# A change to a kernel

A Trainium2 kernel in Tile for eight cores. Each change is traced through the code before it is run; then its result is given, and at the end why.

## The inputs

From the reference program:

~~~python
D_MODEL = 1024
BATCH = 1
SEQ = 1024
DEPTH = 2
CHUNK = 64
N_MIXERS = 2
N_S5 = (DEPTH + 1) // 2
N_GLA = DEPTH // 2
S5_GROUP = 16
S5_GROUPS = D_MODEL // S5_GROUP
S5_STATE = 64
DT_MIN = 1e-3
DT_MAX = 1e-1
GLA_HEADS = 4
GLA_QK = D_MODEL // 2
GLA_DK = GLA_QK // GLA_HEADS
GLA_DV = D_MODEL // GLA_HEADS
GLA_GATE_RANK = 16
GLA_GATE_TAU = 16.0
GLA_IN = 2 * GLA_QK + D_MODEL + GLA_GATE_RANK + D_MODEL
D_FF = 4 * D_MODEL
EPS = 1e-6
kernel_name = "chunk_causal_s5_gla_hybrid"
~~~

The reference program's inputs, by name, type and shape, before any split over the cores:

~~~text
x: bfloat16 [1, 1024, 1024]
c: bfloat16 [1, 1024]
w_ada: bfloat16 [2, 1024, 6144]
b_ada: bfloat16 [2, 6144]
norm_mix: bfloat16 [2, 1024]
norm_mlp: bfloat16 [2, 1024]
s5_a_re: bfloat16 [1, 64, 64]
s5_a_im: bfloat16 [1, 64, 64]
s5_log_dt: bfloat16 [1, 64]
s5_b_re: bfloat16 [1, 64, 64, 16]
s5_b_im: bfloat16 [1, 64, 64, 16]
s5_c_re: bfloat16 [1, 64, 16, 64]
s5_c_im: bfloat16 [1, 64, 16, 64]
s5_d: bfloat16 [1, 1024]
s5_w_glu: bfloat16 [1, 1024, 2048]
gla_w_in: bfloat16 [1, 1024, 3088]
gla_w_gate2: bfloat16 [1, 16, 512]
gla_b_gate: bfloat16 [1, 512]
gla_g_norm: bfloat16 [1, 1024]
gla_w_out: bfloat16 [1, 1024, 1024]
w_ff1: bfloat16 [2, 1024, 4096]
w_ff2: bfloat16 [2, 4096, 1024]
norm_final: bfloat16 [1024]
~~~

## The kernel

This version passes the check below.

~~~python
import math
from contextlib import ExitStack
import numpy as np
import concourse.bass as bass
import concourse.tile as tile
from concourse import mybir
from concourse.kernels.custom_comms.mesh import tile_mesh_allgather_device, tile_mesh_alltoall_device
_R8 = ("core_a", "core_b", "hbm")
ALL = [list(range(8))]
BF = mybir.dt.bfloat16
F32 = mybir.dt.float32
ACT = mybir.ActivationFunctionType
OP = mybir.AluOpType
ET = mybir.EngineType
EPS = 1e-6
MAGIC = 12582912.0
TWO_PI = 6.2831845
def input_shard_spec():
    return {
        "s5_a_re": (None, _R8, None),
        "s5_a_im": (None, _R8, None),
        "s5_log_dt": (None, _R8),
        "s5_b_re": (None, _R8, None, None),
        "s5_b_im": (None, _R8, None, None),
        "s5_c_re": (None, _R8, None, None),
        "s5_c_im": (None, _R8, None, None),
        "s5_d": (None, _R8),
    }
def _const_tables():
    ident = np.eye(128, dtype=np.float32)
    rep = np.zeros((128, 128), np.float32)
    for g in range(8):
        for h in range(16):
            for s in range(8):
                rep[g * 16 + h, s * 16 + h] = 1.0
    maskg = np.zeros((128, 8), np.float32)
    for ch in range(128):
        maskg[ch, ch // 16] = 1.0
    mc = np.zeros((128, 16), np.float32)
    ms = np.zeros((128, 8), np.float32)
    for t in range(128):
        mc[t, t // 8] = 1.0
        ms[t, t % 8] = 1.0
    pw = np.array([7, 6, 5, 4, 3, 2, 1, 0, 1, 2, 3, 4, 5, 6, 7, 8], np.float32)
    cidx = np.arange(128, dtype=np.float32)
    cst = np.concatenate(
        [ident, rep, maskg, np.tile(pw, (128, 1)), np.tile(cidx, (128, 1)), mc, ms], axis=1
    ).astype(np.float32)
    seg = np.zeros((128, 128), np.float32)
    for j in range(8):
        for r in range(j + 1, 8):
            for c in range(16):
                seg[j * 16 + c, r * 16 + c] = 1.0
    seg = np.concatenate([seg, seg.T], axis=1).astype(np.float32)
    pm = np.zeros((8, 8), np.float32)
    for p in range(8):
        pm[p, p] = 1.0
    return cst, pm, seg
def kernel(tc: tile.TileContext, ins: dict, outs: list) -> None:
    nc = tc.nc
    cst_np, pm_np, seg_np = _const_tables()
    CW = cst_np.shape[1]
    cst_d = nc.inline_tensor(cst_np, name="cst_table")
    seg_d = nc.inline_tensor(seg_np, name="seg_table")
    pm_d = nc.inline_tensor(pm_np, name="pm_table")
    out = outs[0]
    with (
        tc.sbuf_pool(name="wp", bufs=1) as wp,
        tc.sbuf_pool(name="sb", bufs=1) as sb,
        tc.psum_pool(name="ps", bufs=1) as ps,
        ExitStack() as ctx,
        ExitStack() as sched,
    ):
        pid = nc.partition_id()
        def W():
            return wp.tile([128, 4096], BF, name="wchunk", tag="W", bufs=12)
        def PA(name="pa"):
            return ps.tile([128, 512], F32, name=name, tag="A", bufs=6)
        def PT(name="pt"):
            return ps.tile([128, 1024], BF, name=name, tag="T", bufs=2)
        KEEP = {"cst", "identb", "pv", "neghalf", "half", "segt", "moda", "xtb", "junkA", "zr", "csb", "modo", "modm", "modo1", "modm1", "moda1", "mods", "nfb", "gnb", "wg2", "wglr"}
        sched.enter_context(tc.manual_schedule(engines={ET.PE, ET.SP, ET.DVE, ET.Activation, ET.Pool}))
        phase = [ctx.enter_context(tc.sbuf_pool(name="s5p", bufs=1))]
        def T(shape, dt, name, tag=None, bufs=1):
            keep = name in KEEP or (name[:2] in ("A_", "rv", "ss", "rs") and name not in ("rsx", "ssx", "rsx1", "sst"))
            return (sb if keep else phase[0]).tile(shape, dt, name=name, tag=tag or name, bufs=bufs)
        x = ins["x"]
        xv = x.rearrange("b (c s) d -> c (b s) d", s=8)
        cst = T([128, CW], F32, "cst")
        prow1 = T([9, 128], BF, "prow1")
        prow2 = T([56, 128], BF, "prow2")
        arow = T([8, 2, 2, 64], BF, "arow")
        dtb = T([128, 8], BF, "dtb")
        BB = T([128, 3, 8, 16], BF, "BB")
        Craw = T([128, 2, 64], BF, "Craw")
        xo = T([128, 8, 128], BF, "xo")
        xtb = T([128, 1024], BF, "xtb")
        pmb = T([128, 8], F32, "pmb")
        bre = ins["s5_b_re"][0].rearrange("g p h -> p g h")
        bim = ins["s5_b_im"][0].rearrange("g p h -> p g h")
        def dup(a):
            return a.unsqueeze(1).broadcast_to([8, 2, 64])
        nc.scalar.dma_start(arow[:, 0], dup(ins["s5_a_re"][0]))
        nc.sync.dma_start(prow1[0:8, :], ins["c"].rearrange("a (k p) -> (a k) p", p=128))
        nc.scalar.dma_start(arow[:, 1], dup(ins["s5_a_im"][0]))
        nc.sync.dma_start(prow1[8:9, :], ins["s5_d"][0:1, :])
        nc.scalar.dma_start(dtb[:], ins["s5_log_dt"][0:1, :].broadcast_to([128, 8]))
        nc.sync.dma_start(cst[:], cst_d[:, :])
        nc.scalar.dma_start(Craw[:, 0, :], ins["s5_c_re"][0].rearrange("g h p -> (g h) p"))
        nc.sync.dma_start(BB[0:64, 0], bre)
        nc.scalar.dma_start(Craw[:, 1, :], ins["s5_c_im"][0].rearrange("g h p -> (g h) p"))
        nc.sync.dma_start(BB[64:128, 0], bim)
        nc.sync.dma_start(BB[0:64, 1], bim)
        nc.sync.dma_start(BB[64:128, 1], bre)
        nc.sync.dma_start(xtb[:], x[0, bass.ds(pid * 128, 128), :])
        ident32 = cst[:, 0:128]
        rep32 = cst[:, 128:256]
        maskg = cst[:, 256:264]
        pw = cst[:, 264:280]
        cidx = cst[:, 280:408]
        maskc = cst[:, 408:424]
        masks = cst[:, 424:432]
        big_dmas = []
        def sync_dep(d, on, why):
            tc.add_manual_dep(
                d.ins, on.ins.name,
                mybir.DependencyInfo(mybir.DependencyClass.Sync, mybir.DependencyReason.DATA),
                reason=why,
            )
        def big_dma(dst, src, hold=None):
            half = dst.shape[1] // 2
            for sl in (slice(0, half), slice(half, 2 * half)):
                d = nc.sync.dma_start(dst[:, sl], src[:, sl])
                if hold is not None:
                    sync_dep(d, hold, "a message goes first")
                    hold = None
                if len(big_dmas) >= 3:
                    sync_dep(d, big_dmas[-3], "bounded loads in flight")
                big_dmas.append(d)
        wada = []
        for l in range(2):
            for kh in range(2):
                t = W()
                wada.append(t)
                big_dma(
                    t[:, 0:3072].rearrange("p (ko c) -> p ko c", ko=4),
                    ins["w_ada"][l, kh * 512 : kh * 512 + 512, bass.ds(pid * 768, 768)].rearrange(
                        "(ko p) c -> p ko c", p=128
                    ),
                )
            if l == 0:
                nc.sync.dma_start(xo[:], xv[:, :, bass.ds(pid * 128, 128)])
        def load_cols(w2d, c0, hold=None):
            t = W()
            big_dma(
                t[:].rearrange("p (ko c) -> p ko c", ko=8),
                w2d[:, c0 : c0 + 512].rearrange("(ko p) c -> p ko c", p=128),
                hold,
            )
            return t[:].rearrange("p (ko c) -> p ko c", ko=8)
        def load_rows(w2d, r0):
            t = W()
            big_dma(
                t[:].rearrange("p (ko c) -> p ko c", ko=4),
                w2d[r0 : r0 + 512, :].rearrange("(ko p) c -> p ko c", p=128),
            )
            return t[:].rearrange("p (ko c) -> p ko c", ko=4)
        nfb = T([128, 1024], BF, "nfb")
        gnb = T([128, 1024], BF, "gnb")
        wg2 = T([16, 512], BF, "wg2")
        wglr = T([128, 8, 16], BF, "wglr")
        nc.sync.dma_start(wglr[:], ins["gla_w_in"][0, :, 2048:2064].rearrange("(ko p) c -> p ko c", p=128))
        nc.sync.dma_start(wg2[:], ins["gla_w_gate2"][0])
        segt = T([128, 256], F32, "segt")
        nc.sync.dma_start(segt[:], seg_d[:, :])
        seg, segT = segt[:, 0:128], segt[:, 128:256]
        nc.sync.dma_start(gnb[:], ins["gla_g_norm"][0:1, :].broadcast_to([128, 1024]))
        nc.sync.dma_start(nfb[:], ins["norm_final"][:].unsqueeze(0).broadcast_to([128, 1024]))
        neghalf = T([128, 8], F32, "neghalf")
        nc.vector.memset(neghalf[:], -0.5)
        halfpi = T([128, 1], F32, "halfpi")
        nc.vector.memset(halfpi[:], math.pi / 2)
        half = T([128, 1], F32, "half")
        nc.vector.memset(half[:], 0.5)
        E = T([128, 8, 15, 16], BF, "E")
        zc = T([128, 8, 129], BF, "zc")
        zs = T([128, 8, 129], BF, "zs")
        nc.vector.memset(E[:, :, 8:15, :], 0.0)
        nc.vector.memset(zc[:, :, 0:1], 0.0)
        nc.vector.memset(zs[:, :, 0:1], 0.0)
        nc.gpsimd.dma_start(prow2[0:16, :], ins["norm_mix"].rearrange("a (k p) -> (a k) p", p=128))
        for l in range(2):
            nc.gpsimd.dma_start(
                prow2[44 + 6 * l : 50 + 6 * l, :],
                ins["b_ada"][l, bass.ds(pid * 768, 768)].rearrange("(k p) -> k p", p=128),
            )
        nc.gpsimd.dma_start(pmb[:], pm_d[bass.ds(pid, 1), :].broadcast_to([128, 8]))
        nc.gpsimd.dma_start(prow2[16:32, :], ins["norm_mlp"].rearrange("a (k p) -> (a k) p", p=128))
        nc.gpsimd.dma_start(prow2[32:40, :], ins["gla_g_norm"].rearrange("a (k p) -> (a k) p", p=128))
        nc.gpsimd.dma_start(prow2[40:44, :], ins["gla_b_gate"].rearrange("a (k p) -> (a k) p", p=128))
        identb = T([128, 128], BF, "identb")
        nc.vector.tensor_copy(identb[:], ident32)
        junkA = T([128, 1024], BF, "junkA")
        def rstd_of(dst, parts, width):
            v = T([128, width], F32, "rv", bufs=2)
            if len(parts) == 2:
                nc.gpsimd.tensor_scalar(v[:], parts[0], parts[1], EPS, OP.add, OP.add)
            else:
                nc.gpsimd.tensor_scalar(v[:], parts[0], EPS, None, OP.add)
            nc.gpsimd.tensor_tensor(dst, v[:], neghalf[:, 0:width], OP.pow)
        pta = PT("a_ps")
        for i in range(2):
            nc.tensor.transpose(pta[:, i * 8 : i * 8 + 8], arow[:, i].rearrange("g r n -> g (r n)"), identb[0:8, 0:8])
        nc.tensor.transpose(pta[:, 16:25], prow1[:], identb[0:9, 0:9])
        dt = T([128, 8], F32, "dt")
        nc.scalar.activation(dt[:], dtb[:], ACT.Exp)
        aa = T([128, 2, 8], F32, "aa")
        nc.vector.tensor_copy(aa[:].rearrange("p i g -> p (i g)"), pta[:, 0:16])
        ar, ai = aa[:, 0, :], aa[:, 1, :]
        ard = T([128, 8], F32, "ard")
        nc.vector.tensor_tensor(ard[:], ar, dt[:], OP.mult)
        g16 = [128, 8, 16]
        pexp = T(g16, F32, "pexp")
        nc.vector.tensor_tensor(pexp[:], ard[:].unsqueeze(2).broadcast_to(g16), pw.unsqueeze(1).broadcast_to(g16), OP.mult)
        mag = T(g16, F32, "mag")
        nc.scalar.activation(mag[:], pexp[:], ACT.Exp)
        trn = T([128, 8], F32, "trn")
        nc.vector.scalar_tensor_tensor(trn[:], ai, 1.0 / (2.0 * math.pi), dt[:], OP.mult, OP.mult)
        def reduce_turns(dst, src, rnd):
            nc.vector.tensor_scalar(rnd, src, MAGIC, MAGIC, OP.add, OP.subtract)
            nc.vector.tensor_tensor(dst, src, rnd, OP.subtract)
        rnd8 = T([128, 8], F32, "rnd8")
        t0 = T([128, 8], F32, "t0")
        reduce_turns(t0[:], trn[:], rnd8[:])
        ptn = T(g16, F32, "ptn")
        rnd16 = T(g16, F32, "rnd16")
        nc.vector.tensor_tensor(ptn[:], t0[:].unsqueeze(2).broadcast_to(g16), pw.unsqueeze(1).broadcast_to(g16), OP.mult)
        ptr = T(g16, F32, "ptr")
        reduce_turns(ptr[:], ptn[:], rnd16[:])
        pv1 = T([128, 9], F32, "pv1")
        nc.vector.tensor_copy(pv1[:], pta[:, 16:25])
        cth = T([128, 8], F32, "cth")
        nc.scalar.activation(cth[:], pv1[:, 0:8], ACT.Tanh, scale=0.5)
        pab = T(g16, F32, "pab")
        nc.scalar.activation(pab[:], ptr[:], ACT.Abs)
        psin = T(g16, F32, "psin")
        nc.scalar.activation(psin[:], ptr[:], ACT.Sin, scale=TWO_PI)
        pcos = T(g16, F32, "pcos")
        nc.scalar.activation(pcos[:], pab[:], ACT.Sin, scale=-TWO_PI, bias=halfpi[:])
        iv = T([128, 4, 8], F32, "iv")
        nc.gpsimd.tensor_tensor(iv[:, 0], ar, ar, OP.mult)
        nc.gpsimd.tensor_tensor(iv[:, 1], ai, ai, OP.mult)
        nc.gpsimd.tensor_tensor(iv[:, 0], iv[:, 0], iv[:, 1], OP.add)
        Cab = T([128, 2, 128], BF, "Cab")
        nc.gpsimd.tensor_copy(Cab[:, 0, 0:64], Craw[:, 0, :])
        nc.gpsimd.tensor_scalar(Cab[:, 0, 64:128], Craw[:, 1, :], -1.0, None, OP.mult)
        nc.gpsimd.tensor_scalar(Cab[:, 1, 0:64], Craw[:, 1, :], -1.0, None, OP.mult)
        nc.gpsimd.tensor_scalar(Cab[:, 1, 64:128], Craw[:, 0, :], -1.0, None, OP.mult)
        nc.gpsimd.tensor_scalar(BB[0:64, 1], BB[0:64, 1], -1.0, None, OP.mult)
        nc.gpsimd.tensor_scalar(BB[:, 2], BB[:, 0], -1.0, None, OP.mult)
        gc = [128, 8, 128]
        ctn = T(gc, F32, "ctn")
        nc.vector.tensor_tensor(
            ctn[:], ptr[:, :, 15:16].broadcast_to(gc), cidx.unsqueeze(1).broadcast_to(gc), OP.mult
        )
        nc.vector.reciprocal(iv[:, 0], iv[:, 0])
        nc.vector.tensor_tensor(iv[:, 1], ar, iv[:, 0], OP.mult)
        nc.vector.tensor_tensor(iv[:, 2], ai, iv[:, 0], OP.mult)
        nc.vector.tensor_scalar(iv[:, 3], iv[:, 2], -1.0, None, OP.mult)
        c2 = T([128, 8], F32, "c2")
        nc.vector.tensor_scalar(c2[:], cth[:], 1.0, 0.5, OP.add, OP.mult)
        cs32 = T([128, 8], F32, "cs32")
        csb = T([128, 8, 2], BF, "csb")
        nc.vector.tensor_tensor(cs32[:], c2[:], pv1[:, 0:8], OP.mult)
        nc.vector.tensor_copy(csb[:, :, 0], cs32[:])
        nc.vector.tensor_tensor(csb[:, :, 1], cs32[:], csb[:, :, 0], OP.subtract)
        crn = T(gc, F32, "crn")
        ctr = T(gc, F32, "ctr")
        nc.vector.tensor_scalar(crn[:], ctn[:], MAGIC, MAGIC, OP.add, OP.subtract)
        ptc = PT("c_ps")
        for i in range(2):
            nc.tensor.transpose(ptc[:, i * 128 : i * 128 + 128], Cab[:, i, :], identb[:])
        ptt = PT("prowT_ps")
        nc.tensor.transpose(ptt[:, 8:64], prow2[:], identb[0:56, 0:56])
        CC = T([128, 3, 8, 16], BF, "CC")
        nc.scalar.copy(CC[:, 0:2].rearrange("p i g h -> p (i g h)"), ptc[:, 0:256])
        nc.scalar.mul(CC[:, 2].rearrange("p g h -> p (g h)"), ptc[:, 0:128], -1.0)
        Cn = CC[:, 0]
        ssx = T([128, 1], F32, "ssx")
        nc.scalar.activation(junkA[:], xtb[:], ACT.Square, scale=1.0 / 32.0, accum_out=ssx[:])
        Lr = T(g16, F32, "Lr")
        nc.vector.tensor_tensor(Lr[:], mag[:], pcos[:], OP.mult)
        Li = T(g16, F32, "Li")
        nc.vector.tensor_tensor(Li[:], mag[:], psin[:], OP.mult)
        fm = T([128, 3, 8], F32, "fm")
        nc.vector.tensor_scalar(
            fm[:, 0:3:2, :], Lr[:, :, 8].unsqueeze(1).broadcast_to([128, 2, 8]), -1.0, None, OP.add
        )
        nc.vector.tensor_copy(fm[:, 1, :], Li[:, :, 8])
        f1 = T([128, 2, 8], F32, "f1")
        f2 = T([128, 2, 8], F32, "f2")
        ff = T([128, 2, 8], F32, "ff")
        nc.vector.tensor_tensor(f1[:], fm[:, 0:2], iv[:, 1:2, :].broadcast_to([128, 2, 8]), OP.mult)
        nc.vector.tensor_tensor(f2[:], fm[:, 1:3], iv[:, 2:4, :], OP.mult)
        nc.vector.tensor_tensor(ff[:], f1[:], f2[:], OP.add)
        b2 = [128, 2, 8, 16]
        Bb = T(b2, F32, "Bb")
        bt = T(b2, F32, "bt")
        nc.vector.tensor_tensor(Bb[:], BB[:, 0:2], ff[:, 0].unsqueeze(1).unsqueeze(3).broadcast_to(b2), OP.mult)
        nc.vector.tensor_tensor(bt[:], BB[:, 1:3], ff[:, 1].unsqueeze(1).unsqueeze(3).broadcast_to(b2), OP.mult)
        nc.vector.tensor_tensor(Bb[:], Bb[:], bt[:], OP.add)
        V = T([128, 8, 8, 16], BF, "V")
        Wm = T([128, 8, 8, 16], BF, "Wm")
        hb = [128, 4, 8, 16]
        def outer(eng, L, p0, M_, hf, name):
            gs = slice(hf * 4, hf * 4 + 4)
            o = T(hb, BF, name, bufs=2)
            eng.tensor_tensor(
                o[:], L[:, gs, p0 : p0 + 8].unsqueeze(3).broadcast_to(hb), M_[:, gs, :].unsqueeze(2).broadcast_to(hb), OP.mult
            )
            return o
        rsx1 = T([128, 1], F32, "rsx1")
        rstd_of(rsx1[:], [ssx[:]], 1)
        rmask = T([128, 16], F32, "rmask")
        nc.vector.tensor_scalar(rmask[:], maskc, rsx1[:], None, OP.mult)
        prm = PA("rm_ps")
        nc.tensor.matmul(prm[0:16, 0:8], rmask[:], masks, start=True, stop=True)
        rrow = T([16, 8], F32, "rrow")
        rsx = T([128, 8], F32, "rsx")
        e2 = [outer(nc.gpsimd, Li, 0, Bb[:, 1], hf, "e2") for hf in range(2)]
        e1 = [outer(nc.vector, Lr, 0, Bb[:, 0], hf, "e1") for hf in range(2)]
        nc.vector.tensor_copy(rrow[:], prm[0:16, 0:8])
        tile_mesh_allgather_device(tc, rsx[:], rrow[:], "R p f -> S (R p) f", replica_groups=ALL)
        nc.vector.tensor_tensor(E[:, 0:4, 0:8, :], e1[0][:], e2[0][:], OP.add)
        nc.vector.tensor_tensor(ctr[:], ctn[:], crn[:], OP.subtract)
        nc.vector.tensor_tensor(E[:, 4:8, 0:8, :], e1[1][:], e2[1][:], OP.add)
        pv = T([128, 64], F32, "pv")
        nc.vector.tensor_copy(pv[:, 8:64], ptt[:, 8:64])
        nsel = T([128, 8], F32, "nsel")
        nown = T([128, 1], F32, "nown")
        nc.vector.tensor_tensor(nsel[:], pv[:, 8:16], pmb[:], OP.mult)
        nc.vector.tensor_reduce(nown[:], nsel[:], mybir.AxisListType.X, OP.add)
        ownv = T([128, 3], F32, "ownv")
        nc.vector.tensor_copy(ownv[:, 2:3], pv1[:, 8:9])
        def mod_gemv(l):
            pmod = PA("mod_ps")
            for b in range(6):
                for ko in range(8):
                    wt = wada[l * 2 + ko // 4][:, 0:3072].rearrange("p (ko c) -> p ko c", ko=4)
                    nc.tensor.matmul(
                        pmod[:, 2 * b : 2 * b + 2],
                        wt[:, ko % 4, b * 128 : b * 128 + 128],
                        csb[:, ko, :],
                        start=(ko == 0),
                        stop=(ko == 7),
                    )
            return pmod
        pte = PT("e_ps")
        ptev = pte[:].rearrange("p (g c) -> p g c", g=8)
        ETt = T([128, 8, 192], BF, "ETt")
        pmod = mod_gemv(0)
        modo = T([128, 6], F32, "modo")
        nc.vector.tensor_tensor(modo[:], pmod[:, 0:12:2], pv[:, 52:58], OP.add)
        nc.vector.tensor_tensor(modo[:], pmod[:, 1:12:2], modo[:], OP.add)
        pmt = PA("modT_ps")
        nc.tensor.transpose(pmt[0:6, 0:128], modo[:], ident32)
        modm = T([6, 128], F32, "modm")
        nc.vector.tensor_copy(modm[:], pmt[0:6, 0:128])
        nc.scalar.activation(crn[:], ctr[:], ACT.Abs)
        w1_, w2_ = [None, None], [None, None]
        w1_[0] = outer(nc.gpsimd, Lr, 8, CC[:, 1], 0, "w1")
        moda = T([48, 128], F32, "moda")
        tile_mesh_allgather_device(tc, moda[:], modm[:], "R p f -> S (R p) f", replica_groups=ALL)
        for hf in range(2):
            gs = slice(hf * 4, hf * 4 + 4)
            for g in range(hf * 4, hf * 4 + 4):
                nc.tensor.transpose(ptev[:, g], E[:, g, 0:8, :].rearrange("p j h -> p (j h)"), identb[:])
            ett = nc.scalar.copy(ETt[:, gs, 0:128], ptev[:, gs])
            nc.vector.tensor_scalar(ETt[:, gs, 128:192], ptev[:, gs, 0:64], -1.0, None, OP.mult)
        xn = T([128, 8, 8, 16], BF, "xn")
        for s in range(8):
            xos = xo[:, s, :].rearrange("p (g h) -> p g h", g=8)
            if s % 4 == 3:
                nc.scalar.mul(xn[:, :, s, :], xos, rsx[:, s : s + 1])
            else:
                nc.vector.tensor_scalar(xn[:, :, s, :], xos, rsx[:, s : s + 1], None, OP.mult)
        sinT = T(gc, BF, "sinT")
        nc.scalar.activation(sinT[:], ctr[:], ACT.Sin, scale=TWO_PI)
        cosT = T(gc, BF, "cosT")
        nc.scalar.activation(cosT[:], crn[:], ACT.Sin, scale=-TWO_PI, bias=halfpi[:])
        M = T([128, 8, 128], BF, "M")
        for hf in range(2):
            pm = PA("m_ps")
            for gg in range(4):
                g = hf * 4 + gg
                for t in range(8):
                    o = gg * 128 + t * 16
                    nc.tensor.matmul(
                        pm[:, o : o + 16],
                        E[:, g, 7 - t : 15 - t, :].rearrange("p j h -> p (j h)"),
                        Cn[:, g, :],
                        start=True,
                        stop=True,
                    )
            nc.scalar.copy(M[:, hf * 4 : hf * 4 + 4, :].rearrange("p g c -> p (g c)"), pm[:])
        ptu = PT("u_ps")
        ptu2 = PT("u_ps2")
        u = T([128, 8, 128], BF, "u")
        def usrc(g):
            return (ptu if g % 2 == 0 else ptu2)[:, g * 128 : g * 128 + 128]
        for g in range(8):
            nc.tensor.transpose(usrc(g), xn[:, g].rearrange("p s h -> p (s h)"), identb[:])
        v1 = [outer(nc.vector, Lr, 8, CC[:, 0], hf, "v1") for hf in range(2)]
        v2 = [outer(nc.vector, Li, 8, CC[:, 1], hf, "v2") for hf in range(2)]
        w2_[0] = outer(nc.gpsimd, Li, 8, CC[:, 2], 0, "w2")
        nc.gpsimd.tensor_tensor(Wm[:, 0:4], w1_[0][:], w2_[0][:], OP.add)
        w1_[1] = outer(nc.gpsimd, Lr, 8, CC[:, 1], 1, "w1")
        w2_[1] = outer(nc.gpsimd, Li, 8, CC[:, 2], 1, "w2")
        nc.gpsimd.tensor_tensor(Wm[:, 4:8], w1_[1][:], w2_[1][:], OP.add)
        for hf in range(2):
            nc.vector.tensor_tensor(V[:, hf * 4 : hf * 4 + 4], v1[hf][:], v2[hf][:], OP.add)
        pmo = PA("mods_ps")
        nc.tensor.transpose(pmo[:, 0:48], moda[:], ident32[0:48, 0:48])
        mods = T([128, 2, 8, 6], F32, "mods")
        mv = mods[:].rearrange("p l r b -> p l (r b)")
        def vec(l, v):
            return mv[:, l, v * 8 : v * 8 + 8]
        Asc = {}
        def make_scales(l):
            for nm, v, base in (("mix", 1, 8), ("mlp", 4, 24)):
                a = T([128, 8], F32, "A_%s%d" % (nm, l))
                nc.vector.scalar_tensor_tensor(
                    a[:], vec(l, v), 1.0, pv[:, base + 8 * l : base + 8 * l + 8], OP.add, OP.mult
                )
                Asc[nm, l] = a
        own = T([128, 2, 8], F32, "own")
        osel = T([128, 2], F32, "osel")
        nc.vector.tensor_tensor(
            own[:], pmo[:, 0:16].rearrange("p (v k) -> p v k", v=2), pmb[:].unsqueeze(1).broadcast_to([128, 2, 8]), OP.mult
        )
        nc.vector.tensor_reduce(osel[:], own[:], mybir.AxisListType.X, OP.add)
        nc.vector.scalar_tensor_tensor(ownv[:, 0:1], osel[:, 1:2], 1.0, nown[:], OP.add, OP.mult)
        nc.vector.tensor_copy(ownv[:, 1:2], osel[:, 0:1])
        dia = T([128, 3, 8], F32, "dia")
        d3 = [128, 3, 8]
        nc.vector.tensor_tensor(
            dia[:], maskg.unsqueeze(1).broadcast_to(d3), ownv[:].unsqueeze(2).broadcast_to(d3), OP.mult
        )
        prep = PA("rep_ps")
        nc.tensor.matmul(prep[:, 0:24], rep32, dia[:].rearrange("p v g -> p (v g)"), start=True, stop=True)
        gsd = T([128, 3, 8], F32, "gsd")
        nc.vector.tensor_copy(gsd[:].rearrange("p v g -> p (v g)"), prep[:, 0:24])
        Dd = T([128, 8, 128], BF, "Dd")
        nc.gpsimd.tensor_tensor(
            Dd[:], ident32.unsqueeze(1).broadcast_to(gc), gsd[:, 2, :].unsqueeze(2).broadcast_to(gc), OP.mult
        )
        for g in range(8):
            if g % 2 == 0:
                nc.vector.tensor_scalar(u[:, g, :], usrc(g), gsd[:, 0, g : g + 1], gsd[:, 1, g : g + 1], OP.mult, OP.add)
            else:
                nc.scalar.activation(
                    u[:, g, :], usrc(g), ACT.Identity, scale=gsd[:, 0, g : g + 1], bias=gsd[:, 1, g : g + 1]
                )
        nc.vector.tensor_copy(mods[:, 0], pmo[:, 0:48].rearrange("p (r b) -> p r b", r=8))
        z = T([128, 8, 128], BF, "z")
        zin = T([128, 8, 128], BF, "zin")
        zi2 = T([128, 8, 128], BF, "zi2")
        zt = T([128, 8, 8, 16], BF, "zt")
        pws = []
        for hf in range(2):
            pw1, pw2 = PA("w_ps"), PA("w2_ps")
            pws.append((pw1, pw2))
            for gg in range(4):
                g = hf * 4 + gg
                nc.tensor.matmul(pw1[:, gg * 128 : gg * 128 + 128], ETt[:, g, 0:128], u[:, g, :], start=True, stop=True)
                nc.tensor.matmul(pw2[:, gg * 128 : gg * 128 + 128], ETt[:, g, 64:192], u[:, g, :], start=True, stop=True)
        pmod1 = mod_gemv(1)
        def rotate_in(hf):
            gs = slice(hf * 4, hf * 4 + 4)
            p1, p2 = (p[:].rearrange("p (g c) -> p g c", g=4) for p in pws[hf])
            nc.vector.tensor_tensor(zin[:, gs, :], p1, cosT[:, gs, :], OP.mult)
            nc.vector.tensor_tensor(zi2[:, gs, :], p2, sinT[:, gs, :], OP.mult)
            nc.vector.tensor_tensor(zin[:, gs, :], zin[:, gs, :], zi2[:, gs, :], OP.add)
        def scan_out(hf, eng):
            gs = slice(hf * 4, hf * 4 + 4)
            for g in range(hf * 4, hf * 4 + 4):
                nc.vector.tensor_tensor_scan(
                    z[:, g, :], mag[:, g, 15:16].broadcast_to([128, 128]), zin[:, g, :], 0.0, OP.mult, OP.add
                )
            eng.tensor_tensor(zc[:, gs, 1:129], z[:, gs, :], cosT[:, gs, :], OP.mult)
            eng.tensor_tensor(zs[:, gs, 1:129], z[:, gs, :], sinT[:, gs, :], OP.mult)
        def y_out(hf):
            py = PA("y_ps")
            for gg in range(4):
                g = hf * 4 + gg
                o = py[:, gg * 128 : gg * 128 + 128]
                nc.tensor.matmul(o, u[:, g, :], Dd[:, g, :], start=True, stop=False)
                nc.tensor.matmul(o, u[:, g, :], M[:, g, :], start=False, stop=False)
                nc.tensor.matmul(o, zc[:, g, 0:128], V[:, g].rearrange("p t h -> p (t h)"), start=False, stop=False)
                nc.tensor.matmul(o, zs[:, g, 0:128], Wm[:, g].rearrange("p t h -> p (t h)"), start=False, stop=True)
            return nc.scalar.activation(
                zt[:, :, hf * 4 : hf * 4 + 4, :].rearrange("p t g h -> p g t h"),
                py[:].rearrange("p (g t h) -> p g t h", g=4, t=8),
                ACT.Gelu_apprx_tanh,
            )
        rotate_in(0)
        scan_out(0, nc.gpsimd)
        y_out(0)
        rotate_in(1)
        scan_out(1, nc.vector)
        gelu_out = y_out(1)
        make_scales(0)
        zr = T([128, 1024], BF, "zr")
        tile_mesh_alltoall_device(
            tc, zr[:], zt[:].rearrange("p t g h -> p (t g h)"), "R (S c) f -> S (R c) f", replica_groups=ALL
        )
        modo1 = T([128, 6], F32, "modo1")
        nc.vector.tensor_tensor(modo1[:], pmod1[:, 0:12:2], pv[:, 58:64], OP.add)
        nc.vector.tensor_tensor(modo1[:], pmod1[:, 1:12:2], modo1[:], OP.add)
        pmt1 = PA("modT_ps")
        nc.tensor.transpose(pmt1[0:6, 0:128], modo1[:], ident32)
        modm1 = T([6, 128], F32, "modm1")
        nc.vector.tensor_copy(modm1[:], pmt1[0:6, 0:128])
        moda1 = T([48, 128], F32, "moda1")
        tile_mesh_allgather_device(tc, moda1[:], modm1[:], "R p f -> S (R p) f", replica_groups=ALL)
        ctx.close()
        phase[0] = ctx.enter_context(tc.sbuf_pool(name="late", bufs=1, reuse_waits="tile"))
        nc.gpsimd.tensor_scalar(gnb[:], gnb[:], 0.5, None, OP.mult)
        h4 = [128, 4, 128]
        smask = T(h4, F32, "smask")
        nc.gpsimd.memset(smask[:], 1.0)
        nc.gpsimd.memset(smask[:, :, 0:1], 0.0)
        gbuf = T([128, 8192], BF, "gbuf", tag="oa")
        gcur = [0]
        def carve(shape, name):
            n = int(np.prod(shape[1:]))
            v = gbuf[:, gcur[0] : gcur[0] + n]
            gcur[0] += n
            if len(shape) == 3:
                v = v.rearrange("p (a b) -> p a b", a=shape[1])
            elif len(shape) == 4:
                v = v.rearrange("p (a b c) -> p a b c", a=shape[1], b=shape[2])
            return v
        scT = carve([128, 4, 128], "scT")
        nc.gpsimd.memset(scT[64:128, :, 0:64], 0.0)
        segb = T([128, 128], BF, "segb")
        nc.gpsimd.tensor_copy(segb[:], seg)
        gates = {}
        def make_gate(l, v, scale):
            g32 = T([128, 8], F32, "g32", bufs=2)
            gb = T([128, 2, 8], BF, "gb", bufs=2)
            nc.vector.tensor_scalar(g32[:], vec(l, v), scale, None, OP.mult)
            nc.vector.tensor_copy(gb[:, 0], g32[:])
            nc.vector.tensor_tensor(gb[:, 1], g32[:], gb[:, 0], OP.subtract)
            gt = T([128, 1024], F32, "gate%d%d" % (l, v))
            for n in range(2):
                pg = PA("gate_ps")
                for k in range(4):
                    kb = n * 4 + k
                    for i in range(2):
                        nc.tensor.matmul(
                            pg[:, k * 128 : k * 128 + 128], gb[:, i, kb : kb + 1].broadcast_to([128, 128]), identb[:],
                            start=(i == 0), stop=(i == 1),
                        )
                nc.scalar.copy(gt[:, n * 512 : n * 512 + 512], pg[:])
            gates[l, v] = gt
        zT = T([128, 8, 16, 8], BF, "zT")
        for hf in range(2):
            ptz = PT("z_ps")
            for t in range(4):
                o = (hf * 4 + t) * 128
                nc.tensor.transpose(ptz[:, t * 128 : t * 128 + 128], zr[:, o : o + 128], identb[:])
            zsrc = ptz[:, 0:512].rearrange("p (t r c) -> p r c t", t=4, r=8)
            zdst = zT[:, :, :, hf * 4 : hf * 4 + 4]
            if hf == 0:
                nc.vector.tensor_copy(zdst, zsrc)
            else:
                nc.scalar.copy(zdst, zsrc)
        PIECES = ((0, 512), (512, 256), (768, 256))
        xr = T([128, 1024], F32, "xr")
        wglu = ins["s5_w_glu"][0]
        zk = [zT[:, k].rearrange("p c t -> p (c t)") for k in range(8)]
        ssq = T([128, 4], F32, "ssq", bufs=2)
        def square_piece(i, ss):
            o, w = PIECES[i]
            nc.scalar.activation(
                junkA[:, o : o + w], xr[:, o : o + w], ACT.Square, scale=1.0 / 32.0, accum_out=ss[:, i : i + 1]
            )
        def glu_out(i, sg, pvl):
            o, w = PIECES[i]
            nc.vector.tensor_tensor(sg, sg, pvl, OP.mult)
            nc.vector.tensor_tensor(xr[:, o : o + w], sg, xtb[:, o : o + w], OP.add)
        sgs = []
        for n in range(2):
            ns = slice(n * 512, n * 512 + 512)
            wg = load_cols(wglu, 1024 + n * 512, ett if n == 0 else None)
            wv = load_cols(wglu, n * 512)
            pgt = PA("glu_g")
            for k in range(8):
                nc.tensor.matmul(pgt[:], zk[k], wg[:, k, :], start=(k == 0), stop=(k == 7))
            th = T([128, 512], F32, "glu_th", tag="f0", bufs=2)
            nc.scalar.activation(th[:], pgt[:], ACT.Tanh, scale=0.5)
            sg = T([128, 512], F32, "glu_sg", tag="f1", bufs=2)
            if n == 0:
                make_gate(0, 2, 0.5)
                nc.vector.scalar_tensor_tensor(sg[:], th[:], 1.0, gates[0, 2][:, ns], OP.add, OP.mult)
                pvl = PA("glu_v")
                for k in range(8):
                    nc.tensor.matmul(pvl[:], zk[k], wv[:, k, :], start=(k == 0), stop=(k == 7))
                glu_out(0, sg[:], pvl[:])
            else:
                nc.vector.scalar_tensor_tensor(sg[:], th[:], 1.0, gates[0, 2][:, ns], OP.add, OP.mult)
                square_piece(0, ssq)
                for i in (1, 2):
                    o = PIECES[i][0] - 512
                    pvl = PA("glu_v")
                    for k in range(8):
                        nc.tensor.matmul(pvl[:, 0:256], zk[k], wv[:, k, o : o + 256], start=(k == 0), stop=(k == 7))
                    glu_out(i, sg[:, o : o + 256], pvl[:, 0:256])
                    square_piece(i, ssq)
        def layer1_vectors():
            pmo1 = PA("mods_ps")
            nc.tensor.transpose(pmo1[:, 0:48], moda1[:], ident32[0:48, 0:48])
            nc.vector.tensor_copy(mods[:, 1], pmo1[:, 0:48].rearrange("p (r b) -> p r b", r=8))
            make_scales(1)
        def rstd_of_row(ss, tag):
            s01 = T([128, 1], F32, "s01", bufs=2)
            v = T([128, 1], F32, "rv1", bufs=2)
            rs = T([128, 1], F32, "rs_row", bufs=2)
            nc.vector.tensor_scalar(s01[:], ss[:, 0:1], ss[:, 1:2], EPS, OP.add, OP.add)
            nc.vector.tensor_tensor(v[:], ss[:, 2:3], s01[:], OP.add)
            nc.gpsimd.tensor_tensor(rs[:], v[:], neghalf[:, 0:1], OP.pow)
            return rs
        KO = (0, 5, 1, 6, 2, 7, 3, 4)
        def norm_T(l, nm, vsh, ss, filler=None):
            rs = rstd_of_row(ss, "%s%d" % (nm, l))
            if filler is not None:
                filler()
            hn = T([128, 640], BF, "hn")
            hn2 = T([128, 384], BF, "hn2")
            nc.vector.tensor_scalar(hn[:], xr[:, 0:640], rs[:], None, OP.mult)
            nc.scalar.mul(hn2[:], xr[:, 640:1024], rs[:])
            pts = [PT("h_ps"), PT("h_ps2")]
            for k in range(8):
                hk = hn[:, k * 128 : k * 128 + 128] if k < 5 else hn2[:, k * 128 - 640 : k * 128 - 512]
                nc.tensor.transpose(pts[k // 5][:, k * 128 : k * 128 + 128], hk, identb[:])
            hT = T([128, 8, 128], BF, "hT", bufs=2)
            A = Asc[nm, l]
            sh = vec(l, vsh)
            for k in range(8):
                src = pts[k // 5][:, k * 128 : k * 128 + 128]
                if k < 5:
                    nc.vector.tensor_scalar(hT[:, k, :], src, A[:, k : k + 1], sh[:, k : k + 1], OP.mult, OP.add)
                else:
                    nc.scalar.activation(hT[:, k, :], src, ACT.Identity, scale=A[:, k : k + 1], bias=sh[:, k : k + 1])
            return hT
        def residual_piece(py, i, gate, ss):
            o, w = PIECES[i]
            tt = T([128, 512], F32, "res_t", tag="f2", bufs=2)
            nc.vector.tensor_tensor(tt[:, 0:w], py, gate[:, o : o + w], OP.mult)
            nc.vector.tensor_tensor(xr[:, o : o + w], xr[:, o : o + w], tt[:, 0:w], OP.add)
            square_piece(i, ss)
        def mlp(l, ss, filler=None, holds={}, inside=None):
            hT = norm_T(l, "mlp", 3, ss, filler)
            w1 = ins["w_ff1"][l]
            w2 = ins["w_ff2"][l]
            aT = T([128, 32, 128], BF, "aT")
            for m in range(8):
                w1c = load_cols(w1, m * 512, holds.get(m))
                pa = PA("ff1")
                for mi in range(4):
                    for i, ko in enumerate(KO):
                        nc.tensor.matmul(
                            pa[:, mi * 128 : mi * 128 + 128], w1c[:, ko, mi * 128 : mi * 128 + 128], hT[:, ko, :],
                            start=(i == 0), stop=(i == 7),
                        )
                if m == 2 and inside is not None:
                    inside()
                rl = T([128, 512], F32, "relu", bufs=2)
                nc.scalar.activation(rl[:], pa[:], ACT.Relu)
                nc.vector.tensor_tensor(
                    aT[:, m * 4 : m * 4 + 4, :].rearrange("p a b -> p (a b)"), rl[:], rl[:], OP.mult
                )
            py = [PA("ff2")[:, 0:w] for _, w in PIECES]
            w2c = [load_rows(w2, kc * 512) for kc in range(8)]
            def mm(kk, i):
                o, w = PIECES[i]
                nc.tensor.matmul(
                    py[i], aT[:, kk, :], w2c[kk // 4][:, kk % 4, o : o + w], start=(kk == 0), stop=(kk == 31)
                )
            for kk in range(24):
                for i in range(3):
                    mm(kk, i)
            ss2 = T([128, 4], F32, "ssq", bufs=2)
            for i in range(3):
                for kk in range(24, 32):
                    mm(kk, i)
                residual_piece(py[i], i, gates[l, 5], ss2)
            return ss2
        def inside_mlp0():
            make_gate(0, 5, 1.0)
            layer1_vectors()
            make_gate(1, 2, 1.0)
            make_gate(1, 5, 1.0)
        ssq = mlp(0, ssq, None, {2: gelu_out}, inside_mlp0)
        win = ins["gla_w_in"][0]
        hT = norm_T(1, "mix", 0, ssq)
        pgl = ps.tile([128, 512], F32, name="glr_ps", tag="T", bufs=2)
        for i, ko in enumerate(KO):
            nc.tensor.matmul(pgl[0:16, 0:128], wglr[:, ko, :], hT[:, ko, :], start=(i == 0), stop=(i == 7))
        glrT = T([16, 128], BF, "glrT")
        nc.vector.tensor_copy(glrT[:], pgl[0:16, 0:128])
        def heads_T(p, w, heads):
            for h in heads:
                for ko in range(8):
                    nc.tensor.matmul(
                        p[:, h * 128 : h * 128 + 128], w[:, ko, h * 128 : h * 128 + 128], hT[:, ko, :],
                        start=(ko == 0), stop=(ko == 7),
                    )
        def tok_proj(p, c0, hold=None):
            w = load_cols(win, c0, hold)
            for ko in range(8):
                nc.tensor.matmul(p[:], hT[:, ko, :], w[:, ko, :], start=(ko == 0), stop=(ko == 7))
        wk = load_cols(win, 512)
        pk = PA("k_ps")
        pga = ps.tile([128, 512], F32, name="gate_pre", tag="T", bufs=2)
        for h in range(4):
            nc.tensor.matmul(pga[:, h * 128 : h * 128 + 128], wg2[:, h * 128 : h * 128 + 128], glrT[:], start=True, stop=True)
        zg = T(h4, F32, "zg", tag="f0", bufs=2)
        nc.vector.tensor_tensor(
            zg[:], pga[:].rearrange("p (h t) -> p h t", h=4), pv[:, 48:52].unsqueeze(2).broadcast_to(h4), OP.add
        )
        za = T(h4, F32, "za", tag="f1", bufs=2)
        zb = T(h4, F32, "zb", tag="f2", bufs=2)
        nc.scalar.activation(za[:], zg[:], ACT.Tanh, scale=0.5)
        nc.vector.scalar_tensor_tensor(zb[:], za[:], -1.0, za[:], OP.mult, OP.max)
        lnv = T(h4, F32, "lnv", tag="f1", bufs=2)
        nc.scalar.activation(lnv[:], zb[:], ACT.Ln, scale=0.5, bias=half[:])
        la = T(h4, F32, "la", tag="f2", bufs=2)
        nc.vector.scalar_tensor_tensor(la[:], zg[:], 0.0, lnv[:], OP.min, OP.add)
        gcs = T(h4, F32, "gcs", tag="f0", bufs=2)
        nc.vector.tensor_tensor_scan(
            gcs[:].rearrange("p h t -> p (h t)"), smask[:].rearrange("p h t -> p (h t)"),
            la[:].rearrange("p h t -> p (h t)"), 0.0, OP.mult, OP.add,
        )
        kx = T(h4, F32, "kx", tag="f1", bufs=2)
        nc.vector.tensor_tensor(kx[:], gcs[:, :, 127:128].broadcast_to(h4), gcs[:], OP.subtract)
        gtm = T([128, 4], F32, "gtm")
        nc.vector.tensor_copy(gtm[:], gcs[:, :, 127])
        kd = T(h4, BF, "kd")
        nc.scalar.activation(kd[:], kx[:], ACT.Exp, scale=1.0 / 16.0)
        kx0 = T([128, 4, 64], F32, "kx0")
        nc.vector.tensor_tensor(kx0[:], gcs[:, :, 63:64].broadcast_to([128, 4, 64]), gcs[:, :, 0:64], OP.subtract)
        gtr = T([128, 4], F32, "gtr")
        tile_mesh_alltoall_device(tc, gtr[:], gtm[:], "R (S c) f -> S (R c) f", replica_groups=ALL, stream="decay")
        heads_T(pk, wk, range(4))
        vb = carve([128, 1024], "vb")
        pvv = [PA("v_ps") for _ in range(2)]
        for n in range(2):
            tok_proj(pvv[n], 1024 + n * 512)
        nc.scalar.copy(vb[:, 0:512], pvv[0][:])
        pk4 = pk[:].rearrange("p (h t) -> p h t", h=4)
        kT2 = carve(h4, "kT2")
        nc.vector.tensor_tensor(kT2[:], pk4, kd[:], OP.mult)
        nc.scalar.copy(vb[:, 512:1024], pvv[1][:])
        kd0 = T([128, 4, 64], BF, "kd0")
        nc.scalar.activation(kd0[:], kx0[:], ACT.Exp, scale=1.0 / 16.0)
        ptk = PT("kt_ps")
        for h in range(4):
            nc.tensor.transpose(ptk[:, h * 128 : h * 128 + 128], kT2[:, h], identb[:])
        xg = T(h4, F32, "xg", tag="f2", bufs=2)
        nc.vector.tensor_tensor(
            xg[:], seg.unsqueeze(1).broadcast_to(h4), gtr[:].unsqueeze(2).broadcast_to(h4), OP.mult
        )
        ktok = carve([128, 4, 128], "ktok")
        nc.vector.tensor_copy(ktok[:].rearrange("p h d -> p (h d)"), ptk[:, 0:512])
        qT = carve(h4, "qT")
        kvm = carve([128, 1024], "kvm")
        pkv = [PA("kv_ps") for _ in range(2)]
        for h in range(4):
            nc.tensor.matmul(
                pkv[h // 2][:, (h % 2) * 256 : (h % 2) * 256 + 256], ktok[:, h, :], vb[:, h * 256 : h * 256 + 256],
                start=True, stop=True,
            )
        pdg = PA("dg_ps")
        nc.tensor.matmul(pdg[:], segT, xg[:].rearrange("p h t -> p (h t)"), start=True, stop=True)
        pq = PA("q_ps")
        heads_T(pq, load_cols(win, 0), range(4))
        nc.scalar.copy(kvm[:, 0:512], pkv[0][:])
        kv_out = nc.vector.tensor_copy(kvm[:, 512:1024], pkv[1][:])
        kT0 = T([128, 4, 64], BF, "kT0")
        nc.vector.tensor_tensor(kT0[:], pk4[:, :, 0:64], kd0[:], OP.mult)
        kvr = T([128, 1024], BF, "kvr")
        tile_mesh_alltoall_device(tc, kvr[:], kvm[:], "R (S c) f -> S (R c) f", replica_groups=ALL)
        wx = T(h4, BF, "wx")
        nc.scalar.activation(wx[:].rearrange("p h t -> p (h t)"), pdg[:], ACT.Exp, scale=1.0 / 16.0)
        nc.vector.tensor_tensor(wx[:], wx[:], segb[:].unsqueeze(1).broadcast_to(h4), OP.mult)
        nc.scalar.mul(qT[:].rearrange("p h t -> p (h t)"), pq[:], 128.0 ** -0.5)
        dd = T([128, 4, 2], F32, "dd")
        nc.scalar.activation(dd[:], gcs[:, :, 63:128:64], ACT.Exp, scale=1.0 / 16.0)
        srg = carve([128, 1024], "srg")
        ths = []
        def r_out(n, prr):
            th = T([128, 512], F32, "glu_th", tag="f0", bufs=2)
            nc.scalar.activation(th[:], prr[:], ACT.Tanh, scale=0.5)
            nc.vector.scalar_tensor_tensor(th[:], th[:], 1.0, prr[:], OP.add, OP.mult)
            nc.vector.tensor_tensor(srg[:, n * 512 : n * 512 + 512], th[:], gnb[:, n * 512 : n * 512 + 512], OP.mult)
        psc = PA("sc_ps")
        for h in range(4):
            o = h * 128
            nc.tensor.matmul(psc[0:64, o : o + 64], kT0[:, h, :], qT[:, h, 0:64], start=True, stop=True)
            nc.tensor.matmul(psc[:, o + 64 : o + 128], kT2[:, h, :], qT[:, h, 64:128], start=True, stop=True)
        pscv = psc[:].rearrange("p (h t) -> p h t", h=4)
        nc.vector.tensor_copy(scT[0:64, :, :], pscv[0:64])
        nc.vector.tensor_copy(scT[64:128, :, 64:128], pscv[64:128, :, 64:128])
        ppx = [PA("px_ps") for _ in range(2)]
        for h in range(4):
            nc.tensor.matmul(
                ppx[h // 2][:, (h % 2) * 256 : (h % 2) * 256 + 256], wx[:, h, :], kvr[:, h * 256 : h * 256 + 256],
                start=True, stop=True,
            )
        pst = carve([128, 1024], "pst")
        nc.scalar.copy(pst[:, 0:512], ppx[0][:])
        st_out = nc.vector.tensor_copy(pst[:, 512:1024], ppx[1][:])
        sst = T([128, 1024], BF, "sst")
        tile_mesh_alltoall_device(tc, sst[:], pst[:], "R (S c) f -> S (R c) f", replica_groups=ALL)
        prr = [PA("r_ps"), PA("r_ps")]
        tok_proj(prr[0], 2064)
        tok_proj(prr[1], 2064 + 512)
        qd = carve([128, 4, 2, 64], "qd")
        nc.vector.tensor_tensor(
            qd[:], qT[:].rearrange("p h (c t) -> p h c t", c=2), dd[:].unsqueeze(3).broadcast_to([128, 4, 2, 64]), OP.mult
        )
        r_out(0, prr[0])
        r_out(1, prr[1])
        og = carve([128, 1024], "og")
        pos = [PA("o_ps") for _ in range(4)]
        for h in range(4):
            nc.tensor.matmul(pos[h][:, 0:256], scT[:, h, :], vb[:, h * 256 : h * 256 + 256], start=True, stop=False)
        for h in (0, 2, 1, 3):
            nc.tensor.matmul(
                pos[h][:, 0:256], qd[:, h].rearrange("p c t -> p (c t)"), sst[:, h * 256 : h * 256 + 256],
                start=False, stop=True,
            )
        ss4 = T([128, 4], F32, "ss4")
        rs4 = T([128, 4], F32, "rs4")
        os_ = T([128, 4, 256], F32, "os_")
        for h in (0, 1, 2, 3):
            nc.scalar.activation(
                junkA[:, 0:256], pos[h][:, 0:256], ACT.Square, scale=1.0 / 16.0, accum_out=ss4[:, h : h + 1]
            )
        for h in (2, 3, 0, 1):
            nc.vector.tensor_tensor(os_[:, h], pos[h][:, 0:256], srg[:, h * 256 : h * 256 + 256], OP.mult)
        for hp in range(2):
            rstd_of(rs4[:, 2 * hp : 2 * hp + 2], [ss4[:, 2 * hp : 2 * hp + 2]], 2)
        ogT = T([128, 8, 128], BF, "hT", tag="hT", bufs=2)
        wout = ins["gla_w_out"][0]
        wos = [load_cols(wout, 0), load_cols(wout, 512)]
        pyo = [PA("wout_ps")[:, 0:w] for _, w in PIECES]
        for hp in range(2):
            for h in (2 * hp, 2 * hp + 1):
                nc.vector.tensor_scalar(og[:, h * 256 : h * 256 + 256], os_[:, h], rs4[:, h : h + 1], None, OP.mult)
            pto = PT("og_ps")
            for k in range(4 * hp, 4 * hp + 4):
                nc.tensor.transpose(pto[:, (k % 4) * 128 : (k % 4) * 128 + 128], og[:, k * 128 : k * 128 + 128], identb[:])
            dst = ogT[:, 4 * hp : 4 * hp + 4, :].rearrange("p k t -> p (k t)")
            nc.scalar.copy(dst, pto[:, 0:512])
        ssq = T([128, 4], F32, "ssq", bufs=2)
        for i, (o, w) in enumerate(PIECES):
            oo = o % 512
            for k in range(8):
                nc.tensor.matmul(pyo[i], ogT[:, k, :], wos[o // 512][:, k, oo : oo + w], start=(k == 0), stop=(k == 7))
            residual_piece(pyo[i], i, gates[1, 2], ssq)
        ssq = mlp(1, ssq, None, {2: kv_out, 3: st_out})
        rs = rstd_of_row(ssq, "fin")
        on = T([128, 1024], BF, "on")
        nc.vector.scalar_tensor_tensor(on[:], xr[:], rs[:], nfb[:], OP.mult, OP.mult)
        oa = T([128, 8, 1024], BF, "oa", tag="oa")
        tile_mesh_allgather_device(tc, oa[:], on[:], "R p f -> S p R f", replica_groups=ALL)
        nc.sync.dma_start(out[0].rearrange("(r p) d -> p r d", p=128), oa[:])
~~~

## The check

Each version is built for the chip and then run in the instruction-level simulator with its race detector on. The run must end, and the outputs must be finite and agree with the reference within bounds. A version can fail by a data race, a semaphore race, a deadlock, NaN or inf, wrong values, a read of memory that it has not written, or a refusal by the build. The simulator fills memory that was never written with NaN and refuses most reads of bytes that still belong to an earlier tile. Tile gives a tile its slot at its first write; tiles of one tag take their slots in the order in which the code first writes them, while other ready work may be reordered; a deadlock over slots is found when the kernel is built.

## Change 1, to the kernel above

~~~diff
--- before.py
+++ after.py
@@ -4,6 +4,8 @@
 import concourse.bass as bass
 import concourse.tile as tile
 from concourse import mybir
+from concourse.libnrt import PhysicalAddress
+from concourse.replica_groups import get_dma_mask_from_physical, logical_to_physical_core_id
 from concourse.kernels.custom_comms.mesh import tile_mesh_allgather_device, tile_mesh_alltoall_device
 _R8 = ("core_a", "core_b", "hbm")
 ALL = [list(range(8))]
@@ -26,6 +28,11 @@
         "s5_c_im": (None, _R8, None, None),
         "s5_d": (None, _R8),
     }
+def _route(arm, a, b):
+    base = arm.logical - arm.logical % 8
+    pa = logical_to_physical_core_id(base + a, arm.node_id_4)
+    pb = logical_to_physical_core_id(base + b, arm.node_id_4)
+    return PhysicalAddress.from_phys(pb, node_id=arm.node_id_4), get_dma_mask_from_physical(pa, pb)
 def _const_tables():
     ident = np.eye(128, dtype=np.float32)
     rep = np.zeros((128, 128), np.float32)
@@ -876,5 +883,15 @@
         on = T([128, 1024], BF, "on")
         nc.vector.scalar_tensor_tensor(on[:], xr[:], rs[:], nfb[:], OP.mult, OP.mult)
         oa = T([128, 8, 1024], BF, "oa", tag="oa")
-        tile_mesh_allgather_device(tc, oa[:], on[:], "R p f -> S p R f", replica_groups=ALL)
-        nc.sync.dma_start(out[0].rearrange("(r p) d -> p r d", p=128), oa[:])
+        with tc.collective(replica_groups=ALL, shared_outs=[oa[:]], sems=1) as cc:
+            (recv,) = cc.sems
+            for arm in tc.SwitchCoreId([ET.Pool, ET.SP], n=128):
+                me = arm.logical % 8
+                to, mask = _route(arm, me, 0)
+                cc.remote_dma(
+                    oa[:, me, :], on[:], remote_sem=recv, pid=to.pnc, routing_id=to.rid, dma_engine_mask=mask
+                )
+                if me == 0:
+                    total = sum(_route(arm, r, 0)[1].bit_count() for r in range(8))
+                    cc.wait_inc(recv, total, acquire=[oa[:]])
+                    nc.sync.dma_start(out[0].rearrange("(r p) d -> p r d", p=128), oa[:])
~~~

### Trace

1. The diff, hunk by hunk.
 - Imports: adds `PhysicalAddress`, `get_dma_mask_from_physical` and `logical_to_physical_core_id`. No memory is touched.
 - `_route(arm, a, b)`: host-side arithmetic that gives a destination address and a DMA engine mask for a pair of cores.
 - Tail: the final `tile_mesh_allgather_device` into `oa` goes. A `tc.collective` with one semaphore, `recv`, replaces it. In each arm of a core switch there is one `cc.remote_dma` from `on` to `oa[:, me, :]`. Under `if me == 0` stand a wait and the store to `out[0]`.
 - Tag `oa` (one slot, shared with `gbuf`), `on` and the DRAM tensor `out` are concerned. No PSUM bank and no new SBUF tile.

2. `_route`. `base = arm.logical - arm.logical % 8` puts logical ids 0 to 7 at base 0, 8 to 15 at base 8, and 120 to 127 at base 120. With `a = me` and `b = 0`, core 3 gives the pair (3, 0), core 7 gives (7, 0), and core 11 gives (11, 8). Each sender names the first core of its own group of eight. That agrees with `ALL = [list(range(8))]`. `to.pnc` and `to.rid` come from the same physical id that went into the mask, so address and mask cannot disagree. The address arithmetic closes here.

3. Shapes. `on` is `[128, 1024]` BF. `oa` is `[128, 8, 1024]` BF, so `oa[:, me, :]` is `[128, 1024]` BF. For me = 0 the bytes are 0 to 2047 of each partition, for me = 3 they are 6144 to 8191, and for me = 7 they are 14336 to 16383. The eight blocks are disjoint and fill the 16384 bytes. The later dimension is an element step inside the partition, so the partition comes from dim 0 as the Trainium skill's SBUF page demands. The dtypes match, so no cast is requested. Both sides are SBUF, which DMA may reach.

4. Who writes `on`? `nc.vector.scalar_tensor_tensor(on[:], xr[:], rs[:], nfb[:], OP.mult, OP.mult)` writes the whole tile before the send, under the same name as before. The remote DMA lists `on[:]` as its source, so the read-after-write dependency is on a tracked tile. That closes.

5. Slot of `oa`. Could a peer's block land in core 0 while core 0 still reads `gbuf`? Both carry `tag="oa"` in the `late` pool with one buffer, 8192 BF elements each, 16 KiB. The carved views are `scT`, `vb`, `kT2`, `ktok`, `qT`, `kvm`, `srg`, `pst`, `qd` and `og`. Their last readers are the `og` transposes, which feed `ogT` and then `wout`. All of that precedes `mlp(1, ...)` in code. The block declares `shared_outs=[oa[:]]`, and a collective sends ready signals that its peers wait for. The declaration covers all of `oa`, so a sender should be held until core 0's slot is released. The inside of that handshake is left out, but no printed line contradicts it.

6. The semaphore count. Does `total` match what arrives? The wait in core 0's arm is `sum(_route(arm, r, 0)[1].bit_count() for r in range(8))`. Core r sends with mask `_route(arm, r, 0)[1]`. If each enabled engine posts one increment, then core 0 receives the popcounts for r = 0 through 7, its own send included, which is exactly `total`. The Trainium skill's DMA page says that only the full count means that all data has landed, and here the wait is for the full sum of all senders. No second sender group reaches this `recv`, since base separates the groups. Whether the increments are one for each mask bit is decided in `cc.remote_dma`, whose body is left out. The expression is at least consistent on both sides.

7. Does any core wait for something that never comes? Cores 1 to 7 send and their arms write no wait on `recv`, and nobody sends to them. Core 0 waits for eight sends, and every arm contains the unconditional `cc.remote_dma`. So the sends reach the count and no cycle shows. The self-send in arm 0 is traced before the wait, so core 0 does not wait ahead of its own contribution.

8. Order of the store. `cc.wait_inc(recv, total, acquire=[oa[:]])` names the whole of `oa`, and then `nc.sync.dma_start(out[0].rearrange("(r p) d -> p r d", p=128), oa[:])` reads it. The switch lists `ET.Pool` and `ET.SP`, and the store is on SP. Reading after the acquire, core 0 sees all eight blocks. Row `r * 128 + p` of `out` takes block r, partition p, which matches core r's tokens as loaded through `xtb` from `pid * 128`. Core 0's output is therefore right.

9. What of `out` on cores 1 to 7? In the kernel before the change the last line, `nc.sync.dma_start(out[0]...)`, stands outside any condition, so each of the eight cores fills its own `out` with all 1024 rows. After the change the only line in the kernel that writes `out` is below `if me == 0`. For arm 3, `me` is 3: the arm holds one remote DMA and nothing else. For arm 7 the same. The DMA's destination is `oa` on core 0, not DRAM on any core. So `out` on cores 1 to 7 receives zero of its 1024 rows.

10. Could `out` be one tensor that the eight cores share? `input_shard_spec` describes only inputs, and no printed line gives an output shard. The passing code writes the full tensor from each core, without an order between the cores. If it were one shared tensor, those would be eight unordered writes to the same DRAM bytes. The likely reading is a private, replicated `out` on each core. Memory never written holds NaN in the simulator, so seven of the eight copies would stay NaN.

11. Whether the check looks at every core's copy or takes only core 0's is not shown. The text says that "the outputs must be finite and agree with the reference", and the passing kernel pays for an all-gather so that every core holds the result. This is the point on which the verdict turns.

12. Weighing. Routing, shapes, slot reuse, the semaphore total and the store order all close or are consistent. The riskiest new access is the remote write into `oa`, covered by `shared_outs=[oa[:]]` and `acquire=[oa[:]]`. The one certain loss on every schedule is that cores 1 to 7 never write `out`. If all copies are compared, the first failure is NaN in those outputs; if only core 0's copy is read, the version passes. The forecast leans to NaN in an output, with a considerable chance of a pass.

Verdict before the run: it produces NaN or inf (chance of passing: 43 in 100).

### Result

The version passed the check.

## Why change 1 passed

A near version read memory that it had not written, or went out of bounds:

~~~text
concourse.bass_interp.WorkerFailure: Worker process crashed during simulation: 2 (exit code 1), 3 (exit code 1), 5 (exit code 1), 6 (exit code 1), 7 (exit code 1)
Worker 2 raised RuntimeError: Attempt to read data for sbuf tensor oa_2216 (id: 262) accessed memory that's potentially conflicting with
- ctn_230 (line 93, id: 51)
- gbuf_690 (line 93, id: 116)
(The 
~~~

From that version to this one:

~~~diff
--- before.py
+++ after.py
@@ -886,5 +886,5 @@
         with tc.collective(replica_groups=ALL, shared_outs=[oa[:]], sems=1) as cc:
             (recv,) = cc.sems
-            for arm in tc.SwitchCoreId([ET.Pool], n=128):
+            for arm in tc.SwitchCoreId([ET.Pool, ET.SP], n=128):
                 me = arm.logical % 8
                 to, mask = _route(arm, me, 0)
@@ -895,3 +895,3 @@
                     total = sum(_route(arm, r, 0)[1].bit_count() for r in range(8))
                     cc.wait_inc(recv, total, acquire=[oa[:]])
-        nc.sync.dma_start(out[0].rearrange("(r p) d -> p r d", p=128), oa[:])
+                    nc.sync.dma_start(out[0].rearrange("(r p) d -> p r d", p=128), oa[:])
~~~

The place most likely to break is the read of `oa` by the store. In this version every core sends to core 0 only, through `_route(arm, me, 0)`, so no core but core 0 receives a block of `oa`. The store now stands under `if me == 0`, inside the arm that has `cc.wait_inc(recv, total, acquire=[oa[:]])`. That wait holds no engine by itself. It makes core 0's later read of `oa`, the SP store, wait for the full count of all eight sends. The switch list now also names `ET.SP`, the engine of that store.

In the near version the same store stood after the switch, so all eight cores ran it. The message lists workers 2, 3, 5, 6 and 7 as crashed. Its printed part gives the error of worker 2 alone: a read of `oa_2216` over memory potentially conflicting with `ctn_230` and `gbuf_690`. On those cores nothing wrote `oa`, so the slot still belonged to earlier tiles. The rule comes from the message and the stated check: most reads of bytes still owned by an earlier tile are refused, and the store's read of `oa` was. Moving the store under `if me == 0` removes exactly that read. Core 0's copy is whole, and the pass shows that cores 1 to 7 leaving `out` unwritten does not fail this check.

On a chip. No chip run of this version is shown, and a pass in the simulator leaves that open.

The trace in hindsight. Step 10's "seven of the eight copies would stay NaN" rests on its reading that `out` is private and replicated, which no printed line settles. The pass does not refute that reading: it fits copies that the check does not compare as well as one shared `out`. The false step is the forecast built on it. Step 11 noted that which copies are compared is not shown, yet step 12 still turned the gap into a forecast of NaN in an output. What the code did show is a deliberate gather to one core: destination, count and store all name core 0, and the store is the sole reader of `oa`. Steps 2, 3 and 8 closed the routing, the shapes and the store, and step 6 found the count consistent, so no traced fault on core 0 stood against a pass.

Step 7's "Core 0 waits for eight sends" is loose: `cc.wait_inc` executes nothing here, and the store is what waits. For the same reason its argument that the self-send is "traced before the wait" is not needed, since the wait would not hold that send. Step 5 relies for `oa` on the declared `shared_outs`, and the pass bears that out for core 0. It never asked which cores read `oa`, the question on which the near version failed.

To carry over. When an all-gather becomes a gather to one core, check that every read of the gathered buffer stands in the arm of the receiving core, behind the acquire; do not infer from the passing kernel's replicated store that every core's output copy is compared.
